# A change to a kernel

A Trainium2 kernel in raw Bass. Each change is traced through the code before it is run; then its result is given, and at the end why.

## The inputs

From the reference program:

~~~python
D_MODEL = 1024
BATCH = 1
SEQ = 512
DEPTH = 2
GRID_W = 64
CTX_LEN = 256
EPS = 1e-6
POOL_WINDOWS = (2, 4, 8, 16)
POOL_GROUPS = len(POOL_WINDOWS)
POOL_GROUP_DIM = D_MODEL // 8
POOL_WIDTH = POOL_GROUPS * POOL_GROUP_DIM
SGU_HEADS = 4
SGU_HEAD_DIM = D_MODEL // 8
SGU_WIDTH = SGU_HEADS * SGU_HEAD_DIM
CHUNK = 128
AB_IN = 2 * POOL_WIDTH + 3 * SGU_WIDTH
AB_MIX = POOL_WIDTH + SGU_WIDTH
FNET_HEADS = 4
FNET_HEAD_DIM = D_MODEL // 8
FNET_WIDTH = FNET_HEADS * FNET_HEAD_DIM
MLA_HEADS = 8
QK_NOPE = 64
QK_ROPE = 32
V_DIM = 64
Q_LORA = D_MODEL // 4
KV_LORA = D_MODEL // 8
MLA_WIDTH = MLA_HEADS * V_DIM
CD_IN = 2 * FNET_WIDTH + Q_LORA + KV_LORA + QK_ROPE + MLA_WIDTH
CD_MIX = FNET_WIDTH + MLA_WIDTH
ROPE_AXIS = QK_ROPE // 2
ROPE_BASE = 10000.0
Q_BLOCK = 128
ALPHA = (2 * DEPTH) ** 0.25
BETA = (8 * DEPTH) ** -0.25
N_EVEN = (DEPTH + 1) // 2
N_ODD = DEPTH // 2
CHUNK_2 = 64
HEAD_DIM = 64
N_HEADS_TOTAL = D_MODEL // HEAD_DIM
N_HEADS_B = N_HEADS_TOTAL // 4
def setup_inputs(seed=0):
    out = dict(first_inputs(seed))
    for name, value in second_inputs(seed + 1).items():
        if name != "x":
            out[name + "_2"] = value
    return out
def setup_inputs(seed=0):
    import zlib
    import numpy as np
    out = dict(_drawn_inputs(seed))
    spreads = {}
    factors = {'ctx': 8.0,
     'c_ctx': 5.279,
     'ab_b_mod': 8.0,
     'ab_pool_scale': 8.0,
     'ab_sgu_b': 8.0,
     'cd_b_mod': 8.0,
     'cd_q_norm': 8.0,
     'cd_kv_norm': 8.0,
     'cd_w_q_up': 6.632,
     'diff_lambda_k1_2': 8.0,
     'rel_bias_2': 2.681}
    for name, (base, spread) in spreads.items():
        noise = np.random.default_rng([zlib.crc32(name.encode()), seed]).standard_normal(out[name].shape)
        drawn = base * np.exp(spread * noise) if base else spread * noise
        out[name] = __import__('jax').numpy.asarray(drawn.astype(out[name].dtype))
    for name, factor in factors.items():
        out[name] = (out[name] * factor).astype(out[name].dtype)
    return out
~~~

## The kernel

This version passes the check below. Parts that the changes do not touch are left out, as marked.

~~~python
from contextlib import ExitStack
import math
import numpy as np
import concourse.bass as bass
from concourse import mybir
F32 = mybir.dt.float32
F32R = mybir.dt.float32r
ACT = mybir.ActivationFunctionType
ALU = mybir.AluOpType
AX = mybir.AxisListType
P = 128
D = 1024
KT = D // P
L = 512
LC = 256
LA = L + LC
# ... lines 17 to 31 left out
CW = 256
# ... lines 33 to 59 left out
AB_FAST = (2, 3, 8, 9, 4, 5)
AB_ORDER = (((1, "A11", "a"), (6, "S2", "b"), (2, "A12", "a")), ((5, "S1", "c"), (7, "S3", "b"), (3, "S4", "c"), (4, "A22", "b")))
AB_HALF = 384
# ... lines 63 to 87 left out
    def mark(self, event):
        self.count += self.step
        self.values[event] = self.count
        return self.sem, self.step
# ... lines 92 to 102 left out
        self.slots, self.at = list(slots), 0
# ... lines 104 to 112 left out
def weight_plan():
# ... lines 114 to 121 left out
    for ch, columns in enumerate(CD_CHUNKS):
# ... lines 123 to 130 left out
    for layer in range(DEPTH):
        for f in (1, 2):
            if f == 2:
                for c, (_, pieces) in enumerate(MIX_CHUNKS):
# ... lines 135 to 143 left out
def mix_streams():
# ... lines 145 to 147 left out
    for letter, name, items in (("a", "band_scores", bands), ("b", "band_turn", bands), ("d", "diff_scores", diffs),
                                ("e", "diff_weights", diffs), ("f", "diff_turn", diffs)):
        streams[letter] = [(name, i, *item) for i, item in enumerate(items)]
# ... lines 151 to 194 left out
    at = {letter: iter([step for step in steps if engine in MIX_ENGINES[step[0]].split()]) for letter, steps in mix_streams().items()}
    order = [next(at[letter]) for letter in MIX_LETTERS[engine]]
    assert all(next(rest, None) is None for rest in at.values())
# ... lines 198 to 203 left out
def build(nc, A, out):
# ... lines 205 to 209 left out
    with ctx:
        signals = []
        def signal(name, step=1):
            signals.append(Signal(ctx.enter_context(nc.semaphore(name)), step))
            return signals[-1]
        cols_landed, ident_landed = signal("columns_landed", 16), signal("ident_landed", 16)
        x_landed, ctx_landed = [signal(f"x_landed_{i}", 16) for i in range(NT)], signal("ctx_landed", 16)
        ctx_part_landed = [signal(f"ctx_part_landed_{i}", 16) for i in range(4)]
        raw_landed = [signal(f"raw_landed_{i}", 16) for i in range(2)]
        mod_landed = [signal(f"mod_w_landed_{i}", 16) for i in range(8)]
# ... lines 220 to 226 stand in the diff
        lam_landed, dist_landed = signal("lambda_consts_landed", 16), signal("distances_landed", 16)
        stored = signal("stored", 16)
        psum_full = signal("psum_full")
        w_hi_made, silu_c_made, mod_row_made = signal("w_hi_made"), signal("silu_c_made"), signal("mod_row_made")
        scaled_act, h_hi_made, ab_kept = signal("scaled_by_act"), signal("h_hi_made"), signal("ab_kept")
# ... lines 232 to 242 left out
        scale_made, part_made, h_lo_made = signal("one_plus_scale_made"), signal("scaled_by_dve"), signal("h_lo_made")
# ... lines 244 to 249 left out
        fast_rounded, fast_first = signal("fast_tokens_rounded"), signal("fast_first_mixed")
        fast_summed, fast_kept, fast_mixed, fast_t = signal("fast_summed"), signal("fast_product_kept"), signal("fast_weights_mixed"), signal("fast_tokens_mixed")
# ... lines 252 to 254 left out
        consts_set, zeroed, pooled = signal("consts_set"), signal("pool_in_zeroed"), signal("pooled")
# ... lines 256 to 291 left out
        ab_stage = sb(stage_scope, "ab_stage", [P, 4 * AB_HALF])
# ... lines 293 to 326 left out
        ctx_scope, ab = ExitStack(), ExitStack()
# ... lines 328 to 339 left out
        inv_cnt = sb(ab, "inv_count", [P, LA])
        pool_w = sb(ab, "pool_w", [P, 4, P])
        u_gated = sb(ab, "u_gated", [P, 4, LA])
        v_norm = sb(ab, "v_norm", [P, 6, BANK])
        t2_scope = ExitStack()
        t2_room = sb(t2_scope, "t2_hi", [P, 4 * AB_HALF], F32R)
# ... lines 346 to 351 stand in the diff
        ab_tail = ExitStack()
        ab_spare = [(sb(ab_tail, "spare_hi", [P, 2048], F32R), sb(ab_tail, "spare_lo", [P, 2048], F32R)) for _ in range(2)]
        ab_g, ab_b = sb(ab_tail, "g_row", [P, D]), sb(ab_tail, "b_row", [P, D])
        ab_tail.close()
# ... lines 356 to 458 left out
        def by_k(room, at, nk=4):
            return room[:, at * AB_HALF:(at + nk) * AB_HALF].rearrange("p (k n) -> p k n", k=nk)
        x_plain = x_first[:, :, :].rearrange("p a b -> p (a b)")
        ab_t_hi = {5: by_k(t_room, 0), 7: by_k(rows_room, 0), 6: by_k(t2_room, 0)}
        ab_t_lo = {5: [by_k(t_room, 4)], 7: [by_k(rows_room, 4)], 6: [by_k(t_room, 8, 2), by_k(rows_room, 8, 2)]}
        ab_t_plain = {5: [by_k(x_plain, 4)], 7: [by_k(rows_plain, 4)], 6: [by_k(x_plain, 8, 2), by_k(rows_plain, 8, 2)]}
        def ab_block(k_half, half_):
            return [t[:, 4 * k_half:4 * k_half + 4, half_ * AB_HALF:(half_ + 1) * AB_HALF] for t in ab_tokens]
# ... lines 467 to 472 left out
        def ab_parts(name):
            slot, n, nk = {"A1": (0, 0, 8), "A11": (0, 0, 4), "A12": (0, 4, 4), "S1": (0, 8, 4), "S2": (0, 12, 4), "S12": (0, 8, 8),
# ... lines 475 to 513 left out
        def weights(key):
            nk, n = shape_of(CHUNK[key])
# ... lines 516 to 537 left out
        def rows_of(hd):
            return slice(32 * ROPE_AT[hd % 4], 32 * ROPE_AT[hd % 4] + 32)
# ... lines 540 to 545 left out
        work_order = [("xs", 0, 0), ("xs", 0, 1), ("xc", 0), ("xs", 1, 0), ("xs", 1, 1), ("xs", 2, 0), ("xs", 2, 1), ("xc", 1), ("xs", 3, 0), ("xs", 3, 1), ("xc", 2), ("xc", 3)]
# ... lines 547 to 553 left out
        work_number = {event: i for i, event in enumerate(work_order)}
        def work_tile(event):
            return work[work_number[event] % 3]
        def work_free(event):
# ... lines 558 to 561 left out
            if was[0] == "stage":
                return fast_summed["ab", len(AB_FAST) - 1, "end"]
# ... lines 564 to 569 left out
            return h_lo_made[was]
# ... lines 571 to 575 left out
        def sync_program(sp):
            loaded = [0]
            def raws_to(end):
                while loaded[0] < min(end + 1, len(PLAN)):
                    c = loaded[0]
                    name, layer, kind, c0, n, _ = PLAN[c]
                    nk, width = shape_of(c)
                    if kind == "rows":
                        src = A[name][layer][c0:c0 + 2 * P, :]
                    elif kind == "latents":
                        src = A[name][layer][c0:c0 + L, LATENTS:LATENTS + LATENT_N]
                    elif kind == "pieces":
                        src = A[name][layer][:, c0[-1][0]:c0[-1][0] + c0[-1][1]]
                    elif name == "ab_w_in":
                        src = None
                    else:
                        src = A[name][layer][:, c0:c0 + n]
                    dst = raw[c % 2][:, 0:nk * width].rearrange("p (k n) -> p k n", k=nk)
                    if c > 1:
                        before = key_of[c - 2]
                        if before[0] == "mod":
                            sp.wait_ge(*psum_full["modp", before[1]])
                        else:
                            sp.wait_ge(*w_lo_made[before])
                    if kind == "pieces" and len(c0) == 2:
                        first_piece = A[name][layer][:, c0[0][0]:c0[0][0] + P]
                        sp.dma_start(dst[:, :, 0:P], first_piece.rearrange("(k p) n -> p k n", p=P)).then_inc(*raw_landed[c % 2].mark(("first", c)))
                        dst = dst[:, :, P:CW]
                    src = A["l_ab_w_in"][c0 // CW].rearrange("p (k n) -> p k n", k=KT) if src is None else src.rearrange("(k p) n -> p k n", p=P)
                    sp.dma_start(dst, src).then_inc(*raw_landed[c % 2].mark(c))
                    loaded[0] += 1
# ... lines 607 to 610 left out
            for p in range(4):
# ... lines 612 to 614 left out
                if p == 0:
                    raws_to(1)
                for c in ((0,), (), (1,), (2, 3))[p]:
                    at = slice(2 * c * LC, (2 * c + 2) * LC)
# ... lines 619 to 625 left out
            def late(m):
                s = m % 3 if m < 12 else 0
                before = 8 + m - (1 if m > 12 else 3)
                sp.wait_ge(*psum_full["modp", before + (before < 20 and not before % 2) if m > 2 else 7])
# ... lines 630 to 637 stand in the diff
            sp.dma_start(pool_w[:, :, :], A["ab_pool_w"][0].rearrange("g c d -> c g d")).then_inc(*pool_w_landed.mark("all"))
            late(3)
            late(4)
            raws_to(4)
            late(5)
            late(6)
            late(7)
# ... lines 645 to 662 stand in the diff
            sp.dma_start(sgu_b[:, :, :], A["ab_sgu_b"][0].partition_broadcast(P)).then_inc(*sgu_b_landed.mark("all"))
            raws_to(CHUNK["ab_out", 0] + 2)
            plain_tokens()
            raws_to(CHUNK["ab_out", 0] + 3)
            sp.wait_ge(*h_lo_made["sgu", 3, 1])
            sp.dma_start(ab_g[:, :], A["ab_ln_g"][0].partition_broadcast(P)).then_inc(*g_row_landed.mark("ab"))
            sp.dma_start(ab_b[:, :], A["ab_ln_b"][0].partition_broadcast(P)).then_inc(*b_row_landed.mark("ab"))
            raws_to(CHUNK["cd_in", 0] + 5)
# ... lines 671 to 676 left out
            for i in range(4):
                if i == 2:
                    raws_to(CHUNK["cd_in", 0] + 6)
# ... lines 680 to 685 left out
            raws_to(CHUNK["cd_in", 0] + 6)
# ... lines 687 to 690 left out
            raws_to(CHUNK["cd", 0] + 5)
            sp.wait_ge(*h_lo_made["attn", NT - 1])
            sp.dma_start(cd_g[:, :], A["cd_ln_g"][0].partition_broadcast(P)).then_inc(*g_row_landed.mark("cd"))
            sp.dma_start(cd_b[:, :], A["cd_ln_b"][0].partition_broadcast(P)).then_inc(*b_row_landed.mark("cd"))
            sp.dma_start(pre_g[:, :], A["ffn1_pre_g_2"][0].partition_broadcast(P)).then_inc(*pre_g_landed.mark("cd"))
            def gains(s, layer):
                g = A["mix_post_g_2"] if s[0] == "mix" else A[f"ffn{s[1]}_post_g_2"]
                sp.dma_start(post_g[:, :], g[layer].partition_broadcast(P)).then_inc(*post_g_landed.mark(s))
                if s[0] == "mix":
                    sp.wait_ge(*psum_full["bv", s, 4 * NT - 1])
                if s != ("ffn", 2, DEPTH - 1):
# ... lines 702 to 704 left out
                    sp.dma_start(pre_g[:, :], after.partition_broadcast(P)).then_inc(*pre_g_landed.mark(s))
            before = None
            for layer in range(DEPTH):
                for s in (("ffn", 1, layer), ("mix", layer), ("ffn", 2, layer)):
                    begin = CHUNK["mix_in", layer, 0] if s[0] == "mix" else CHUNK["gate", s[1], layer, 0]
                    if s[0] == "ffn":
                        raws_to(begin + 4)
                        sp.wait_ge(*residual["scaled", before or "cd", NT - 1])
                        gains(s, layer)
                    if s[0] == "mix":
                        raws_to(begin + 3)
                        sp.wait_ge(*psum_full["y", before, NT - 1])
                        sp.dma_start(band_bias[:, :, :], A["l_band_bias"][layer].rearrange("h q k -> q h k")).then_inc(*band_landed.mark(layer))
                        sp.dma_start(far[:, :], A["l_far_bias"][layer].partition_broadcast(P)).then_inc(*band_landed.mark(layer))
# ... lines 719 to 721 left out
                        raws_to(begin + 4)
                        sp.dma_start(sub_g[:, :], A["diff_subln_g_2"][layer].partition_broadcast(P)).then_inc(*lam_landed.mark(layer))
                        for i, name in enumerate(("q1", "k1", "q2", "k2")):
                            sp.dma_start(lam[:, i, :], A[f"diff_lambda_{name}_2"][layer].partition_broadcast(P)).then_inc(*lam_landed.mark(layer))
                        raws_to(CHUNK[s, 3])
                        sp.wait_ge(*weighed["sum", s, 4 * NT - 1])
                        gains(s, layer)
                    before = s
            raws_to(len(PLAN))
# ... lines 731 to 737 left out
        def tensor_program(pe):
# ... lines 739 to 862 left out
            def values_part(p):
# ... lines 864 to 866 left out
                for k in (2 * p, 2 * p + 1):
                    pe.wait_ge(*h_lo_made["xs", p, k % 2])
# ... lines 869 to 874 left out
            def ctx_values_part(p):
                w = weights(("ab_in", 6))
                pe.wait_ge(*h_lo_made["xc", p])
# ... lines 878 to 957 left out
            def fast_products(q, part):
                key, banks = fast_ab[q], fast_banks.setdefault(q, {})
                for product, name, to in AB_ORDER[part]:
# ... lines 961 to 976 left out
                    if q == 0 and product > 3:
                        pe.wait_ge(*fast_t["ab", "lo", product])
# ... lines 979 to 1025 left out
            def ab_ready(k):
                pe.wait_ge(*h_lo_made[("pool", k, 0) if k < 4 else ("sgu", k - 4, 0)])
# ... lines 1028 to 1487 left out
        def scalar_program(act):
# ... lines 1489 to 1499 left out
            def split_hi(key):
                c = CHUNK[key]
                nk, n = shape_of(c)
# ... lines 1503 to 1658 left out
            def tokens_rounded():
                act.wait_ge(*fast_t["ab", "mixed"])
                for product in (6, 5, 7):
                    for i, plain in enumerate(ab_t_plain[product]):
                        nk = 4 // len(ab_t_plain[product])
# ... lines 1664 to 1674 left out
            def first_sums(q):
                key = fast_ab[q]
                act.wait_ge(*fast_first[key])
                hi, _, plain = ab_parts("S12")
# ... lines 1679 to 1682 left out
            def fast_first_half(q):
# ... lines 1684 to 1689 left out
                hi, _, plain = ab_parts("S34")
# ... lines 1691 to 1876 left out
            def ffn(f, layer, before, more):
# ... lines 1878 to 1888 left out
                def hi_blocks(key, name):
                    if name == "A1":
                        act.wait_ge(*raw_landed[CHUNK[key] % 2][CHUNK[key]])
                        act.wait_ge(*psum_full["used", slot_before[key]])
                        dst = w_split[slot_of[key]][0][:, 0:2 * L].rearrange("p (k n) -> p k n", k=KT)
                        src = raw[CHUNK[key] % 2][:, :].rearrange("p (k n) -> p k n", k=KT)[:, :, 0:P]
                    else:
                        dst, src = fast_weights(key, "A22")[0], fast_block(key, 1, 1)
                    act.activation(dst, src, ACT.Copy).then_inc(*w_hi_made.mark((key, name)))
                def hi_mixed(key, name):
                    act.wait_ge(*(fast_first if name in ("S1", "S2") else fast_mixed)[key, name])
                    dst, _, src = fast_weights(key, name)
                    act.activation(dst, src, ACT.Copy).then_inc(*w_hi_made.mark((key, name)))
# ... lines 1902 to 1915 left out
                act.wait_ge(*fast_t["mixed", s])
                for i in range(4):
                    act.activation(t_hi[:, i, :, :], t_plain[:, i, :, :], ACT.Copy).then_inc(*fast_rounded.mark((s, i)))
# ... lines 1919 to 1958 left out
            def mixing(layer, before):
                s = ("mix", layer)
                def put(c0, half_, off, n):
                    dst, scale = feature[c0]
# ... lines 1963 to 2068 left out
        def vector_program(dve):
            def split_lo(key):
                c = CHUNK[key]
                nk, n = shape_of(c)
                hi, lo = split_tiles(key)
                dve.wait_ge(*w_hi_made[key])
                dve.tensor_tensor(lo[:, 0:nk * n], raw[c % 2][:, 0:nk * n], hi[:, 0:nk * n].bitcast(F32),
                                  ALU.subtract).then_inc(*w_lo_made.mark(key))
# ... lines 2077 to 2079 left out
            def split_first(key, rest):
# ... lines 2081 to 2083 left out
                dve.tensor_tensor(lo[:, at], raw[c % 2][:, at], hi[:, at].bitcast(F32),
                                  ALU.subtract).then_inc(*w_lo_made.mark(key if rest else (key, "first")))
            def split_columns(key, j):
# ... lines 2087 to 2089 left out
                dve.tensor_tensor(lo, whole, hi.bitcast(F32), ALU.subtract).then_inc(*w_lo_made.mark(key if j else (key, "first")))
            def split_piece(c, i):
# ... lines 2092 to 2095 left out
                dve.tensor_tensor(lo[:, at], raw[CHUNK[key] % 2][:, at], hi[:, at].bitcast(F32),
                                  ALU.subtract).then_inc(*w_lo_made.mark(key if i == 3 else (key, i)))
            def split_lo_of(event, o, src, hi):
                dve.wait_ge(*h_hi_made[event])
                dve.tensor_tensor(o, src, hi.bitcast(F32), ALU.subtract).then_inc(*h_lo_made.mark(event))
# ... lines 2101 to 2103 left out
            def mod_turn(n):
                dst, name, ch = mods(n)
# ... lines 2106 to 2112 left out
                m.then_inc(*mod_made.mark(("sum", n)))
                freed[event] = mod_made["sum", n]
                dve.wait_ge(*mod_made["sum", n])
                dve.tensor_tensor(out_, out_, col(name, 2 * ch, 2).unsqueeze(2).broadcast_to([P, 2, 2]), ALU.add).then_inc(*mod_made.mark(n))
            def late_turns(numbers):
                dst, name, ch = mods(numbers[0])
# ... lines 2119 to 2123 left out
                m.then_inc(*mod_made.mark(("sum", numbers[-1])))
                freed[event] = mod_made["sum", numbers[-1]]
                dve.wait_ge(*mod_made["sum", numbers[-1]])
                dve.tensor_tensor(dst[:, at, :], dst[:, at, :], col(name, 2 * ch, n).unsqueeze(2).broadcast_to([P, n, 2]), ALU.add).then_inc(
                    *mod_made.mark(numbers[-1]))
            def turn(kind, t, hi, lo, off, scale, shift):
# ... lines 2130 to 2136 left out
                m.then_inc(*part_made.mark(("sum", event)))
                freed[event] = part_made["sum", event]
                dve.wait_ge(*part_made["sum", event])
# ... lines 2140 to 2143 left out
            def layer_norm(s, t, tile, grow, g_row):
# ... lines 2145 to 2171 left out
                if s == "cd":
# ... lines 2173 to 2175 left out
                    dve.scalar_tensor_tensor(out=tile, in0=tile, scalar=stat("ln", i, 12, 13), in1=g_row[:, :], op0=ALU.subtract,
# ... lines 2177 to 2195 left out
            def turn_lo(s, t):
                for h in range(2):
                    event = ("rt", s, t, h)
                    ks, at = slice(4 * h, 4 * h + 4), slice(t * P, (t + 1) * P)
                    split_lo_of(event, main_lo[:, ks, at], full(event).rearrange("p (k n) -> p k n", k=4), main_hi[:, ks, at])
                    freed[event] = h_lo_made[event]
            def last_add(t):
                dve.wait_ge(*residual["x", LAST, t - 1])
                for h in range(2):
                    sl = slice(h * BANK, (h + 1) * BANK)
# ... lines 2206 to 2209 left out
                for h in range(2):
                    sl = slice(h * BANK, (h + 1) * BANK)
                    dve.scalar_tensor_tensor(out=X[:, t, sl], in0=wide[0][:, sl], scalar=stat("rms", t, 2, 3), in1=X[:, t, sl], op0=ALU.mult,
                                             op1=ALU.add).then_inc(*residual.mark(("x", LAST, t, h)))
            def residual_add(s, t):
# ... lines 2215 to 2218 left out
                if t == 0:
                    dve.wait_ge(*post_g_landed[s])
# ... lines 2221 to 2227 left out
            def down(s, nk, sink, more=True, split_ff=None):
                first_chunk, chunks = CHUNK[s, 0], nk // 2
# ... lines 2230 to 2254 left out
            def features(p):
# ... lines 2256 to 2258 left out
                dve.tensor_scalar(scale1[:, 2 * p:2 * p + 2, :], mod_ab[:, 8 + 2 * p:10 + 2 * p, :], 1.0, None, ALU.add).then_inc(*scale_made.mark(("ab", p)))
                event, k = ("xs", p, 1), 2 * p + 1
# ... lines 2261 to 2264 left out
                dve.tensor_scalar(w[:, :], x_turned[:, k, :], scale1[:, k, 0:1], mod_ab[:, k, 0:1], ALU.mult, ALU.add).then_inc(*part_made.mark(("sum", event)))
                if p == 0:
                    split_first(("ab_in", 6), False)
                dve.wait_ge(*part_made["sum", event])
                for j in range(2):
                    split_lo_of(("xs", p, j), ab_lo[0][:, 2 * p + j, :], work_tile(("xs", p, j))[:, :], ab_hi[0][:, 2 * p + j, :])
# ... lines 2271 to 2273 left out
                    split_first(("ab_in", 0), True)
                for c in ((0,), (), (1,), (2, 3))[p]:
                    event, ks = ("xc", c), slice(2 * c, 2 * c + 2)
# ... lines 2277 to 2282 stand in the diff
                dve.wait_ge(*psum_full["v", 7, t])
                for i, ps in zip(heads, places):
                    m = dve.bn_stats(stat("v", i, 0, 6), ps)
                m.then_inc(*v_stats.mark((t, 0)))
                dve.wait_ge(*v_stats[t, 0])
                for i in heads:
                    m = dve.bn_aggr(stat("v", i, 6, 8), stat("v", i, 0, 6))
# ... lines 2290 to 2295 stand in the diff
                m.then_inc(*v_normed.mark(t))
                freed["v", 6, t] = freed["v", 7, t] = v_normed[t]
# ... lines 2298 to 2310 stand in the diff
                dve.tensor_tensor(t1, t1, b11, ALU.subtract)
                for i in range(2):
                    at = slice(2 * i, 2 * i + 2)
                    dve.tensor_tensor(t2[i], t3[:, at, :], b11[:, at, :], ALU.add).then_inc(*fast_t.mark(("ab", "T2", i)))
                for i in range(2):
                    at = slice(2 * i, 2 * i + 2)
# ... lines 2317 to 2330 stand in the diff
                dve.tensor_tensor(lo, by_k(ab_stage, 0), hi.bitcast(F32), ALU.subtract).then_inc(*fast_t.mark(("ab", "lo", 4)))
            def first_parts(q):
                key = fast_ab[q]
                s1, s2 = (ab_parts(name)[2] for name in ("S1", "S2"))
# ... lines 2335 to 2338 left out
                dve.tensor_tensor(s2, s1, fast_block(key, 0, 0), ALU.subtract).then_inc(*fast_first.mark(key))
# ... lines 2340 to 2342 left out
                dve.tensor_tensor(lo, src, hi.bitcast(F32), ALU.subtract).then_inc(*w_lo_made.mark((key, "A1")))
            def first_rests(q):
                key = fast_ab[q]
                hi, lo, plain = ab_parts("S12")
                dve.wait_ge(*w_hi_made[key, "S12"])
                dve.tensor_tensor(lo, plain, hi.bitcast(F32), ALU.subtract).then_inc(*w_lo_made.mark((key, "S12")))
            def last_parts(q):
# ... lines 2350 to 2352 left out
                dve.tensor_tensor(s4, fast_block(key, 1, 0), fast_block(key, 1, 1), ALU.subtract)
                dve.tensor_tensor(s3, fast_block(key, 0, 0), fast_block(key, 0, 1), ALU.subtract).then_inc(*fast_mixed.mark((key, "S3")))
# ... lines 2355 to 2358 left out
                dve.tensor_tensor(lo, fast_block(key, 1, 1), hi.bitcast(F32), ALU.subtract).then_inc(*w_lo_made.mark((key, "A22")))
                hi, lo, plain = ab_parts("S34")
                dve.wait_ge(*w_hi_made[key, "S34"])
                dve.tensor_tensor(lo, plain, hi.bitcast(F32), ALU.subtract).then_inc(*w_lo_made.mark(key))
            def half_sums(q):
                dve.wait_ge(*fast_kept["ab", q, "5"])
                for name in ("6", "5"):
# ... lines 2366 to 2371 stand in the diff
                dve.wait_ge(*psum_full["fast", "ab", q, 3])
                dve.tensor_tensor(ab_places(q)[0], ab_stages("6"), full(event, AB_HALF), ALU.add).then_inc(*fast_summed.mark(("ab", q, "12")))
                freed[event] = fast_summed["ab", q, "12"]
            def last_block(q):
                times = AB_FAST[q] in (4, 5)
# ... lines 2377 to 2381 left out
                if times:
                    rest = ab_target(q)[:, AB_HALF:]
                    dve.wait_ge(*silu_made["fast", "ab", AB_FAST.index(AB_FAST[q] + 4), "rest"])
                    dve.wait_ge(*fast_summed["ab", q, "21"])
                    dve.tensor_tensor(rest, rest, ab_stage[:, AB_HALF:], ALU.mult).then_inc(*fast_summed.mark(("ab", q, "end")))
            def first_block(q):
                event, at = ("fast", "ab", q, "a"), slice(0, AB_HALF)
                dve.wait_ge(*silu_made["fast", "ab", AB_FAST.index(AB_FAST[q] + 4), "first"])
                dve.wait_ge(*psum_full["fast", "ab", q, 2])
                dve.tensor_tensor(ab_target(q)[:, at], ab_target(q)[:, at], full(event, AB_HALF), ALU.mult).then_inc(*fast_summed.mark(("ab", q, "11")))
                freed[event] = fast_summed["ab", q, "11"]
            def fast_first_half(q):
# ... lines 2394 to 2396 left out
                if AB_FAST[q] in (4, 5):
                    first_block(q)
            def fast_second_half(q):
                half_sums(q)
                if q + 1 < len(AB_FAST):
                    first_parts(q + 1)
                middle_blocks(q)
                if q + 1 < len(AB_FAST):
# ... lines 2405 to 2408 left out
            for step in AB_STEPS:
# ... lines 2410 to 2413 left out
                    split_at(CHUNK["ab_in", step[1]])
                elif kind == "turned":
                    late_turns(step[1:])
# ... lines 2417 to 2428 stand in the diff
                kind, g, r = event
                off, n = RANGES[r]
                w = work_tile(event)[:, 0:n]
                dve.wait_ge(*work_free(event))
                dve.wait_ge(*psum_full[event])
                if kind == "pool":
                    dve.scalar_tensor_tensor(out=w, in0=full(event, n), scalar=col("ab_pool_scale", g), in1=silu_ga[:, g, off:off + n],
                                             op0=ALU.mult, op1=ALU.mult).then_inc(*part_made.mark(event))
                    freed[event] = part_made[event]
                    return
                dve.tensor_tensor(w.rearrange("p (q i) -> p q i", i=P), full(event, n).rearrange("p (q i) -> p q i", i=P),
                                  sgu_b[:, g, :].unsqueeze(1).broadcast_to([P, n // P, P]), ALU.add).then_inc(*part_made.mark(("biased", event)))
                freed[event] = part_made["biased", event]
                dve.wait_ge(*part_made["biased", event])
                dve.tensor_tensor(w, w, u_gated[:, g, off:off + n], ALU.mult).then_inc(*part_made.mark(event))
# ... lines 2444 to 2448 left out
            for n, event in enumerate(AB_MID):
                if event == ("sgu", 0, 0):
                    split_at(CHUNK["ab_out", 1])
                    dve.wait_ge(*fast_summed["ab", len(AB_FAST) - 1, "end"])
# ... lines 2453 to 2509 left out
            def fold_tokens(hd):
                near, away = f_in[:, hd, 0:2 * P], f_in[:, hd, 2 * P:]
                dve.wait_ge(*cd_kept["cd", hd // 2, hd % 2])
                dve.tensor_tensor(f_fh[:, hd, :], near, away, ALU.subtract)
# ... lines 2514 to 2516 left out
                dve.tensor_tensor(away[:, P:], near[:, 0:P], near[:, P:], ALU.subtract).then_inc(*f_folded.mark(hd))
# ... lines 2518 to 2593 left out
            def fnet_gate(g):
# ... lines 2595 to 2597 left out
                dve.tensor_tensor(work_tile(event)[:, :], full(event), silu_fg[:, g, :], ALU.mult).then_inc(*part_made.mark(event))
# ... lines 2599 to 2638 left out
            for t in range(NT):
# ... lines 2640 to 2643 left out
                dve.tensor_tensor(wv, full(event).rearrange("p (k n) -> p k n", k=4), silu_dg[:, :, t * P:(t + 1) * P],
                                  ALU.mult).then_inc(*part_made.mark(event))
# ... lines 2646 to 2660 left out
            def ffn(f, layer, before, more):
# ... lines 2662 to 2671 left out
                def mix_tokens():
                    def block(k_half, half_):
                        return [t[:, 4 * k_half:4 * k_half + 4, half_ * quarter:(half_ + 1) * quarter].bitcast(F32) for t in (main_hi, main_lo)]
                    t1, t2, t3, t4 = [t_plain[:, i, :, :] for i in range(4)]
                    b11, b21 = [wide[i][:, :].rearrange("p (k n) -> p k n", k=4) for i in range(2)]
                    dve.wait_ge(*h_lo_made["rt", before, NT - 1, 1])
                    for dst, b in ((t1, block(0, 1)), (b11, block(0, 0)), (t3, block(1, 1)), (b21, block(1, 0))):
                        m = dve.tensor_tensor(dst, b[0], b[1], ALU.add)
                    m.then_inc(*fast_t.mark(("plain", s)))
                    dve.wait_ge(*fast_t["plain", s])
                    dve.tensor_tensor(t3, t3, t1, ALU.subtract).then_inc(*fast_t.mark(("T3", s)))
                    dve.wait_ge(*fast_t["T3", s])
                    dve.tensor_tensor(t1, t1, b11, ALU.subtract)
                    split_at(CHUNK["gate", f, layer, 1])
                    dve.tensor_tensor(t2, t3, b11, ALU.add).then_inc(*fast_t.mark(("T2", s)))
                    dve.wait_ge(*fast_t["T2", s])
                    dve.tensor_tensor(t4, b21, t2, ALU.subtract).then_inc(*fast_t.mark(("mixed", s)))
                def lo_blocks(key, name):
                    dve.wait_ge(*w_hi_made[key, name])
                    if name == "A1":
                        dst, hi = [w_split[slot_of[key]][j][:, 0:2 * L].rearrange("p (k n) -> p k n", k=KT) for j in (1, 0)]
                        src = raw[CHUNK[key] % 2][:, :].rearrange("p (k n) -> p k n", k=KT)[:, :, 0:P]
                    else:
                        hi, dst, _ = fast_weights(key, "A22")
                        src = fast_block(key, 1, 1)
                    dve.tensor_tensor(dst, src, hi.bitcast(F32), ALU.subtract).then_inc(*w_lo_made.mark((key, name)))
                def lo_mixed(key, name):
# ... lines 2699 to 2701 left out
                    hi, lo, plain = fast_weights(key, name)
                    dve.tensor_tensor(lo, plain, hi.bitcast(F32), ALU.subtract).then_inc(*w_lo_made.mark(key if name == "S4" else (key, name)))
                def first_mixed(key):
# ... lines 2705 to 2709 left out
                    dve.tensor_tensor(s2, s1, fast_block(key, 0, 0), ALU.subtract).then_inc(*fast_first.mark((key, "S2")))
                def last_mixed(key):
                    s2, s3, s4 = (fast_weights(key, name)[2] for name in ("S2", "S3", "S4"))
                    dve.tensor_tensor(s3, fast_block(key, 0, 0), fast_block(key, 0, 1), ALU.subtract).then_inc(*fast_mixed.mark((key, "S3")))
                    dve.wait_ge(*fast_first[key, "S2"])
                    dve.tensor_tensor(s4, fast_block(key, 1, 0), s2, ALU.subtract).then_inc(*fast_mixed.mark((key, "S4")))
# ... lines 2716 to 2752 left out
                def ff_rest(c):
                    dve.wait_ge(*ff_hi_made["ff", s, c])
                    at = slice(2 * c, 2 * c + 2)
                    dve.tensor_tensor(ff_lo[:, at, :], ff_plain[:, at, :], ff_hi[:, at, :].bitcast(F32), ALU.subtract).then_inc(*ff_lo_made.mark(("ff", s, c)))
# ... lines 2757 to 2760 left out
                for i in range(4):
                    dve.wait_ge(*fast_rounded[s, i])
                    m = dve.tensor_tensor(t_lo[:, i, :, :], t_plain[:, i, :, :], t_hi[:, i, :, :].bitcast(F32), ALU.subtract)
                m.then_inc(*fast_t.mark(("lo", s)))
# ... lines 2765 to 2795 left out
            def mixing(layer, before):
# ... lines 2797 to 2805 left out
                def minus_lambda():
                    dve.wait_ge(*lam_exp[s])
                    dve.tensor_tensor(lam_s[:, 4:5], lam_s[:, 2:3], lam_s[:, 3:4], ALU.subtract).then_inc(*lam_made.mark(("difference", s)))
# ... lines 2809 to 2811 left out
                for step in MIX_ORDER["dve"]:
# ... lines 2813 to 2854 left out
                    elif kind == "diff_scores":
                        _, i, h, t = step
                        width = (t + 1) * P
                        for mp in range(2):
# ... lines 2859 to 2864 left out
                            if mp == 1 and i > 1:
                                dve.wait_ge(*weighed["sum", s, i - 2])
# ... lines 2867 to 2870 left out
                    elif kind == "diff_weights":
# ... lines 2872 to 2882 left out
                        dve.scalar_tensor_tensor(out=w0, in0=w1, scalar=stat("diff", i, 6, 7), in1=w0, op0=ALU.mult,
                                                 op1=ALU.add).then_inc(*weighed.mark(("sum", s, i)))
# ... lines 2885 to 2914 left out
                    elif kind == "stick_cut":
# ... lines 2916 to 2918 left out
                        dve.tensor_tensor(z[:, :], z[:, :], soft[:, :], ALU.subtract).then_inc(*stick_dve.mark(("cut", s, h)))
# ... lines 2920 to 2934 left out
                    elif kind == "assemble_turn":
                        _, t, part = step
                        k0, k1 = ((0, 3), (3, 5))[part]
                        event, n, at = ("ot", s, t, part), k1 - k0, slice(t * P, (t + 1) * P)
                        split_lo_of(event, main_lo[:, k0:k1, at], full(event, n * P).rearrange("p (k n) -> p k n", k=n), main_hi[:, k0:k1, at])
                        freed[event] = h_lo_made[event]
# ... lines 2941 to 2963 left out
        def gpsimd_program(pool):
# ... lines 2965 to 2969 left out
            pool.wait_ge(*consts_set["half"])
            pool.wait_ge(*psum_full["modp", 7])
            pool.memset(pooled_in[:, :, :], 0.0).then_inc(*zeroed.mark("all"))
# ... lines 2973 to 2979 stand in the diff
                src, width, span, side = pooled_in[:, g, :], LA + 3 * HALO, 1, 0
                while span < window:
                    width -= span
                    dst = sums[:, side, :]
                    pool.tensor_tensor(dst[:, 0:width], src[:, 0:width], src[:, span:span + width], ALU.add).then_inc(*pooled.mark(("sum", g, span)))
                    pool.wait_ge(*pooled["sum", g, span])
# ... lines 2986 to 2992 stand in the diff
                i = {"ab_x": 0, "ab_c": 4, "cd": 6}[s] + t
                rsqrt(("ln", s, t), stat("ln", i, 14, 15), stat("ln", i, 13, 14), 1)
            for step, s, t in AB_TAIL:
# ... lines 2996 to 3123 left out
    A = {n: nc.dram_tensor(f"in_{n}", a.shape, mybir.dt.from_np(a.dtype), kind="ExternalInput").ap()
         for n, a in arrays.items()}
# ... lines 3126 to 3129 left out
~~~

## The check

Each version is built for the chip and then run in the instruction-level simulator with its race detector on. The run must end, and the outputs must be finite and agree with the reference within bounds. A version can fail by a data race, a semaphore race, a deadlock, NaN or inf, wrong values, a read of memory that it has not written, or a refusal by the build. The simulator fills memory that was never written with NaN and refuses most reads of bytes that still belong to an earlier tile.

## Change 1, to the kernel above

~~~diff
--- before.py
+++ after.py
@@ -220,7 +220,7 @@
         late_landed = [signal(f"late_mod_landed_{i}", 16) for i in range(3)]
         pool_w_landed, sgu_w_landed, sgu_b_landed = (signal(f"{n}_landed", 16) for n in ("pool_w", "sgu_w", "sgu_b"))
         pre_g_landed = signal("pre_g_landed", 16)
-        count_landed, post_g_landed = signal("inv_count_landed", 16), signal("post_g_landed", 16)
+        count_landed, post_g_landed = [signal(f"inv_count_landed_{i}", 16) for i in range(2)], signal("post_g_landed", 16)
         g_row_landed, b_row_landed = signal("g_row_landed", 16), signal("b_row_landed", 16)
         dft_d_landed, dft_l_landed, mla_landed = (signal(f"{n}_landed", 16) for n in ("dft_d", "dft_l", "mla"))
         band_landed, stick_landed = signal("band_bias_landed", 16), signal("stick_consts_landed", 16)
@@ -346,6 +346,7 @@
         t2_scope.close()
         sgu_wT = sb(ab, "sgu_wT", [P, 4, P])
         sgu_b = sb(ab, "sgu_b", [P, 4, P])
+        counts_of = [u_gated[:, 3, :] if g % 2 else inv_cnt[:, :] for g in range(4)]
         late_w = [t[:, 0:3, :].rearrange("p a b -> p (a b)")[:, 0:KT * CW].rearrange("p (k n) -> p k n", n=CW) for t in (u_gated, silu_ga)]
         late_w.append(late_sums[:, :, :])
         ab.close()
@@ -630,8 +631,8 @@
                 w, c0 = LATE_MOD[m]
                 sp.dma_start(late_w[s], mod_chunk(w, c0)).then_inc(*late_landed[s].mark(m))
             def inv_count(g):
-                sp.wait_ge(*(pooled[g - 1] if g else psum_full["modp", 8 + 11]))
-                sp.dma_start(inv_cnt[:, :], A["k_inv_count"][g].partition_broadcast(P)).then_inc(*count_landed.mark(g))
+                sp.wait_ge(*(pooled[g - 2] if g > 1 else psum_full["modp", 7 if g else 8 + 11]))
+                sp.dma_start(counts_of[g], A["k_inv_count"][g].partition_broadcast(P)).then_inc(*count_landed[g % 2].mark(g))
             raws_to(3)
             for m in range(3):
                 late(m)
@@ -645,18 +646,17 @@
             raws_to(5)
             for m in range(8, 12):
                 late(m)
+            inv_count(1)
             inv_count(0)
             late(12)
             raws_to(6)
-            for m in range(13, 15):
-                late(m)
+            late(13)
+            inv_count(2)
+            late(14)
+            inv_count(3)
             raws_to(7)
             late(15)
-            inv_count(1)
-            raws_to(8)
-            inv_count(2)
             raws_to(9)
-            inv_count(3)
             raws_to(CHUNK["ab_out", 0])
             sp.wait_ge(*psum_full["fast", "ab", len(AB_FAST) - 1, 6])
             sp.dma_start(sgu_wT[:, :, :], A["l_sgu_turned"]).then_inc(*sgu_w_landed.mark("all"))
@@ -2277,6 +2277,16 @@
                     split_lo_of(event, ab_lo[1][:, ks, :], work_tile(event)[:, :].rearrange("p (k n) -> p k n", k=2), ab_hi[1][:, ks, :])
             for p in range(4):
                 features(p)
+            def plain_half(n):
+                dst, (hi, lo) = ((ab_t_plain[5][0], ab_block(0, 1)), (by_k(x_plain, 0), ab_block(0, 0)), (ab_t_plain[7][0], ab_block(1, 1)),
+                                 (by_k(ab_stage, 0), ab_block(1, 0)))[n // 2]
+                at = slice(2 * (n % 2), 2 * (n % 2) + 2)
+                if n == 0:
+                    dve.wait_ge(*scaled_act["xs", 3, 0])
+                    dve.wait_ge(*scaled_act["xc", 3])
+                    dve.wait_ge(*part_made["sum", ("xs", 3, 1)])
+                    dve.wait_ge(*h_lo_made["xc", 3])
+                dve.tensor_tensor(dst[:, at, :], hi[:, at, :].bitcast(F32), lo[:, at, :].bitcast(F32), ALU.add).then_inc(*fast_t.mark(("ab", "plain")))
             def v_norms(t):
                 heads = [4 * t + hd for hd in range(4)]
                 places = [full(("v", 6 + hd // 2, t), P, hd % 2 * P + v_place(6 + hd // 2, t)) for hd in range(4)]
@@ -2290,6 +2300,7 @@
                 m.then_inc(*v_stats.mark((t, 1)))
                 dve.wait_ge(*v_stats[t, 1])
                 bias_variance(("v", t), v_stat(t, 7), 1.0)
+                plain_half(t)
                 dve.wait_ge(*rsqrt_made["v", t])
                 for hd, i, ps in zip(range(4), heads, places):
                     m = dve.tensor_scalar(v_norm[:, t, hd * P:(hd + 1) * P], ps, stat("v", i, 6, 7), stat("v", i, 8, 9), ALU.subtract, ALU.mult)
@@ -2298,13 +2309,8 @@
             def mix_tokens():
                 (t1,), (t3,), t2 = ab_t_plain[5], ab_t_plain[7], ab_t_plain[6]
                 b11, b21 = by_k(x_plain, 0), by_k(ab_stage, 0)
-                dve.wait_ge(*scaled_act["xs", 3, 0])
-                dve.wait_ge(*scaled_act["xc", 3])
-                dve.wait_ge(*part_made["sum", ("xs", 3, 1)])
-                dve.wait_ge(*h_lo_made["xc", 3])
-                for dst, b in ((t1, ab_block(0, 1)), (b11, ab_block(0, 0)), (t3, ab_block(1, 1)), (b21, ab_block(1, 0))):
-                    m = dve.tensor_tensor(dst, b[0].bitcast(F32), b[1].bitcast(F32), ALU.add)
-                m.then_inc(*fast_t.mark(("ab", "plain")))
+                plain_half(6)
+                plain_half(7)
                 dve.wait_ge(*fast_t["ab", "plain"])
                 dve.tensor_tensor(t3, t3, t1, ALU.subtract).then_inc(*fast_t.mark(("ab", "T3")))
                 dve.wait_ge(*fast_t["ab", "T3"])
@@ -2317,14 +2323,13 @@
                     dve.wait_ge(*fast_t["ab", "T2", i])
                     m = dve.tensor_tensor(b21[:, at, :], b21[:, at, :], t2[i], ALU.subtract)
                 m.then_inc(*fast_t.mark(("ab", "mixed")))
-            def tokens_rest():
-                for product in (6, 5, 7):
-                    dve.wait_ge(*fast_rounded["ab", product])
-                    nk = 4 // len(ab_t_lo[product])
-                    for i, (lo, plain) in enumerate(zip(ab_t_lo[product], ab_t_plain[product])):
-                        hi = ab_t_hi[product][:, nk * i:nk * i + nk, :]
-                        m = dve.tensor_tensor(lo, plain, hi.bitcast(F32), ALU.subtract)
-                    m.then_inc(*fast_t.mark(("ab", "lo", product)))
+            def tokens_rest(product):
+                dve.wait_ge(*fast_rounded["ab", product])
+                nk = 4 // len(ab_t_lo[product])
+                for i, (lo, plain) in enumerate(zip(ab_t_lo[product], ab_t_plain[product])):
+                    hi = ab_t_hi[product][:, nk * i:nk * i + nk, :]
+                    m = dve.tensor_tensor(lo, plain, hi.bitcast(F32), ALU.subtract)
+                m.then_inc(*fast_t.mark(("ab", "lo", product)))
             def last_rest():
                 hi, lo = ab_block(0, 1)
                 dve.wait_ge(*fast_rounded["ab", 4])
@@ -2366,6 +2371,8 @@
                     dve.tensor_tensor(ab_stages(name), ab_stages(name), ab_stages("1"), ALU.add).then_inc(*fast_summed.mark(("ab", q, "half", name)))
             def middle_blocks(q):
                 dve.wait_ge(*fast_summed["ab", q, "half", "5"])
+                if AB_FAST[q] == 9:
+                    dve.wait_ge(*pooled[3])
                 dve.wait_ge(*fast_kept["ab", q, "67"])
                 dve.tensor_tensor(ab_places(q)[2], ab_stages("5"), ab_stages("67"), ALU.add).then_inc(*fast_summed.mark(("ab", q, "22")))
                 event = ("fast", "ab", q, "c")
@@ -2417,12 +2424,14 @@
                 elif kind == "mix":
                     mix_tokens()
                 elif kind == "rounded":
-                    tokens_rest()
+                    tokens_rest(6)
                 elif kind == "last_rounded":
                     last_rest()
                 elif kind == "first_parts":
                     first_parts(0)
                     first_rests(0)
+                    tokens_rest(5)
+                    tokens_rest(7)
                 elif kind == "fast":
                     (fast_second_half if step[2] else fast_first_half)(step[1])
             def mid_product(event):
@@ -2973,7 +2982,7 @@
             for t in (step[1] for step in AB_STEPS if step[0] == "vn"):
                 rsqrt(("v", t), v_stat(t, 8), v_stat(t, 7), 4)
             for g, window in enumerate(POOL_WINDOWS):
-                pool.wait_ge(*count_landed[g])
+                pool.wait_ge(*count_landed[g % 2][g])
                 pool.wait_ge(*ab_kept["ab", 1, 1, 1])
                 if g:
                     pool.wait_ge(*pooled[g - 1])
@@ -2986,7 +2995,7 @@
                     src, side, span = dst, 1 - side, 2 * span
                 for r, (off, n) in enumerate(RANGES):
                     o, a = PAD_OFF[r] - window // 2, pooled_in[:, g, PAD_OFF[r]:PAD_OFF[r] + n]
-                    pool.tensor_tensor(src[:, o:o + n], src[:, o:o + n], inv_cnt[:, off:off + n], ALU.mult).then_inc(*pooled.mark(("mean", g, r)))
+                    pool.tensor_tensor(src[:, o:o + n], src[:, o:o + n], counts_of[g][:, off:off + n], ALU.mult).then_inc(*pooled.mark(("mean", g, r)))
                     pool.wait_ge(*pooled["mean", g, r])
                     pool.tensor_tensor(a, src[:, o:o + n], a, ALU.subtract).then_inc(*pooled.mark(g))
             def ln_deviation(s, t):
~~~

### Trace

1. The diff, hunk by hunk.
- Semaphores: `count_landed` becomes two, `inv_count_landed_0` and `inv_count_landed_1`.
- `counts_of`: odd g uses `u_gated[:, 3, :]`, even g uses `inv_cnt`.
- `inv_count(g)`: new waits, destination and semaphore parity.
- SP order: `inv_count(1)` before `inv_count(0)`, `inv_count(2)` after `late(13)`, `inv_count(3)` after `late(14)`, `raws_to(8)` folded into `raws_to(9)`.
- DVE: new `plain_half(n)`, halves 0 to 5 inside `v_norms(t)`, halves 6 and 7 in `mix_tokens`, whose four waits move to n == 0.
- `tokens_rest(product)`: 6 at "rounded", 5 and 7 after `first_rests(0)`.
- `middle_blocks`: a wait on `pooled[3]` when `AB_FAST[q] == 9`, that is q = 3.
- Pool: waits `count_landed[g % 2][g]` and reads `counts_of[g]`.

2. Semaphore values of the counts. Semaphore 1 gets 16 from g = 1 and 32 from g = 3; semaphore 0 gets 16 from g = 0 and 32 from g = 2. Could the increments of two DMAs mix, so that a wait for 16 is met by parts of both? The Trainium skill's DMA page warns of just this for DMAs in flight that share a semaphore. `inv_count(2)` waits for `pooled[0]`, whose producer already waited for 16 on semaphore 0. `inv_count(3)` waits for `pooled[1]`, which comes after the wait for 16 on semaphore 1. One DMA per semaphore is in flight, and the loads of g = 0 and g = 1, which may overlap, use different semaphores.

3. Overwrite of a count buffer. g = 2 overwrites `inv_cnt`, last read by the mean product of g = 0. That product is followed by `pool.wait_ge(*pooled["mean", g, r])`, and then by the subtraction that marks `pooled.mark(g)`. The last r gives the value waited for, so every mean read of g = 0 is finished. g = 3 over `u_gated[:, 3, :]` is the same with `pooled[1]`.

4. Is `u_gated[:, 3, :]` free when g = 1 lands? A row is LA = 768 words, so group 3 is words 2304 to 3071. `late_w[0]` takes the first KT*CW = 2048 words of groups 0 to 2, so late loads do not touch it. Former tenants of that address are in omitted lines. The load stands after `late(11)` on SP, whose wait is modp 16 (8 + 11 - 3), later than the modp 7 named by the new line; `late(0)` writes other words of the same tensor behind modp 7.

5. When is group 3 written as a result? `last_block` uses `ab_target(q)[:, AB_HALF:]` against `ab_stage[:, AB_HALF:]`, which is 3 × 384 = 1152 words, so a target has 1536 words: two groups. For chunk 9 these are presumably groups 2 and 3; `ab_target` itself is left out. The block "22" is written by DVE in `middle_blocks` after the new `dve.wait_ge(*pooled[3])`, and the blocks "12" and "21" follow on the same queue. The skill calls the VectorE queue strict FIFO, so the wait holds them back. The only early write is the first 384 words ("first"), which falls in group 2. Chunk 8 (q = 2) has the other pair, and chunks 4 and 5 come later on DVE.

6. Does dropping `inv_count(0)` from first place unguard `sums`? `late_sums` is late slot 2, last used by m = 11, modp 19. Pool's g = 0 still waits for `count_landed[0][0]`, whose DMA waited for modp 8 + 11 = 19. g = 1 waits for `pooled[0]`. The earlier landing of g = 1 opens nothing.

7. Deadlock on SP. `inv_count(2)` now blocks `late(14)` and `raws_to(7)` on `pooled[0]`. What does `pooled[0]` need? The v rsqrts, count 0, and `ab_kept["ab", 1, 1, 1]`. Before that SP has passed `raws_to(6)`, which waits for the lo split of chunk 4. By the fast order, index 4 is `("ab_in", 2)`, split in `last_parts(0)`; the ten ab_in chunks sit before `ab_out`, with 6 and 0 early and the six fast ones at 4 to 9. So DVE is already in fast q = 0, past the vn steps, and pool's rsqrts are served. Chunk 1 and its weights were loaded earlier. No printed dependence leads from chunk 1 to late 14 or raw 7.

8. `inv_count(3)` needs `pooled[1]`: count 1 was issued before, so pool proceeds. DVE at q = 3 needs `pooled[3]`; its count is issued before `raws_to(7)`, which is the very load of chunk 9. Pool in its g loop waits for nothing from q = 3. The new wait therefore has no path back to itself.

9. `plain_half` indices. n = 0, 1 write t1 (`x_plain` blocks 4 to 7), n = 2, 3 b11 (blocks 0 to 3), n = 4, 5 t3 in `rows_plain`, n = 6, 7 b21 in `ab_stage`. `at` is 0:2, then 2:4. Sources are blocks (0,1), (0,0), (1,1), (1,0), exactly the removed pairs. All eight halves occur if the vn steps run t = 0 to 5, as v_norm's six tiles and 24 heads suggest.

10. The removed waits: `scaled_act` xs 3 0, `scaled_act` xc 3, `part_made` sum xs 3 1, `h_lo_made` xc 3. All four now stand at n == 0, ahead of the first write. They protect the turned x and context that these rooms held, and the reads of `ab_hi`/`ab_lo`. Could waiting at vn 0 hang? `features(3)` precedes it on DVE, and the ACT part feeds those same features. A further tenant of `rows_plain` between vn 4 and "mix" would lie in unseen lines; none is printed. `ab_stage` is still first written at the old place.

11. `fast_t` marks: "plain" is marked eight times, and the stored value is the last. `dve.wait_ge(*fast_t["ab", "plain"])` therefore requires all eight increments, from one engine, before T3 reads. That matters because the skill says program order does not make a DVE read-after-write safe; here the wait does.

12. `tokens_rest`: PE for q = 0 takes products 1, 6, 2, then 5, 7, 3, 4, so 6 is the first to need a lo. Moving 5 and 7 behind `first_rests(0)` could hang if `w_hi_made[key, "S12"]` needed their lo. ACT's `first_sums` waits for `fast_first[key]`, marked in `first_parts`. In `tokens_rounded` the printed wait is "mixed". PE waits for `fast_t["ab","lo",product]` by name, so the shifted counts follow. Plains 5 and 7 stay in `x_plain` and `rows_plain`, not in `ab_stage`, which ACT reuses.

13. Operand legality: pool reads SBUF only, and `u_gated[:, 3, :]` is [P, 768] F32 like `inv_cnt`; the slice `off:off + n` fits.

14. Weighing. No fault shows. The riskiest access is the count DMA into `u_gated[:, 3, :]`, closed by `dve.wait_ge(*pooled[3])` at its end and by the SP order after `late(11)` at its beginning. The residual risk is an unseen tenant of group 3 or `rows_plain`, which would give a data race. The forecast is that the version passes.

Verdict before the run: it passes the check (chance of passing: 80 in 100).

### Result

The version passed the check. It also gave the right result on a Trainium2 chip.

## Why change 1 passed

A near version failed with a semaphore race:

~~~text
SemaphoreRace: SP (I-120) increments semaphore 128:inv_count_landed from 48 to 64 and is not ordered after Pool (I-28602)'s wait for it >= 48, which can be met by SP (I-116) (incremented it to 48) and also by this update: on hardware the wait may pass after either.
~~~

From that version to this one (the hunks that bear on the fault; 3 others are left out):

~~~diff
--- before.py
+++ after.py
@@ -221,5 +221,5 @@
         pool_w_landed, sgu_w_landed, sgu_b_landed = (signal(f"{n}_landed", 16) for n in ("pool_w", "sgu_w", "sgu_b"))
         pre_g_landed = signal("pre_g_landed", 16)
-        count_landed, post_g_landed = signal("inv_count_landed", 16), signal("post_g_landed", 16)
+        count_landed, post_g_landed = [signal(f"inv_count_landed_{i}", 16) for i in range(2)], signal("post_g_landed", 16)
         g_row_landed, b_row_landed = signal("g_row_landed", 16), signal("b_row_landed", 16)
         dft_d_landed, dft_l_landed, mla_landed = (signal(f"{n}_landed", 16) for n in ("dft_d", "dft_l", "mla"))
@@ -633,5 +633,5 @@
             def inv_count(g):
                 sp.wait_ge(*(pooled[g - 2] if g > 1 else psum_full["modp", 7 if g else 8 + 11]))
-                sp.dma_start(counts_of[g], A["k_inv_count"][g].partition_broadcast(P)).then_inc(*count_landed.mark(g))
+                sp.dma_start(counts_of[g], A["k_inv_count"][g].partition_broadcast(P)).then_inc(*count_landed[g % 2].mark(g))
             raws_to(3)
             for m in range(3):
@@ -2982,5 +2983,5 @@
                 rsqrt(("v", t), v_stat(t, 8), v_stat(t, 7), 4)
             for g, window in enumerate(POOL_WINDOWS):
-                pool.wait_ge(*count_landed[g])
+                pool.wait_ge(*count_landed[g % 2][g])
                 pool.wait_ge(*ab_kept["ab", 1, 1, 1])
                 if g:
~~~

The change lets two count loads be in flight at once: `inv_count(1)` no longer waits for `pooled[0]`, and each later load waits only for `pooled[g - 2]`. The place that could most easily break is the completion count.

In the near version all four loads marked one `inv_count_landed`. Load 3 waited for `pooled[1]`, load 2 for `pooled[0]`, and nothing ordered load 3 after Pool's wait for load 2. The message says so: SP's increment "from 48 to 64" is not ordered after Pool's wait for `>= 48`, which either update can meet. That pair is likely loads 2 and 3, in the order 1, 0, 2, 3.

Here `count_landed[g % 2].mark(g)` gives each parity its own semaphore. Load 2 follows `pooled[0]`, which Pool marks after its wait for 16 on semaphore 0; load 3 follows `pooled[1]` likewise. So one load per semaphore is in flight. The deciding rule comes from the message and from the Trainium skill's DMA page: one semaphore per in-flight slot, since partial completions of two DMAs can fill one count.

The bytes are kept by the same waits, and for `u_gated[:, 3, :]` at the end by `dve.wait_ge(*pooled[3])` when `AB_FAST[q] == 9`. The chip run gave the right result.

The trace in hindsight. Step 2 decided it: it asked whether two loads' increments mix and closed it with `pooled[0]` and `pooled[1]`, the near version's fault.

Step 4 misreads one number: for m = 11 `before` is 16, which is even and below 20, so `late(11)` waits for modp 17, not 16; its conclusion stands, since 17 is also later than 7. Recounted: 768-word rows, group 3 at 2304 to 3071, 2048 late words, 16 then 32 per semaphore, eight "plain" marks.

Step 5 rested on a guess ("presumably groups 2 and 3", `ab_target` left out). Step 7 rested on the unprinted `PLAN` order and wait lists, step 9 on the six vn steps, steps 4 and 10 on unseen tenants. The result settles these as far as the check and one chip run reach: no race, no deadlock.

Step 14 named the bytes of group 3 as riskiest; the near failure lay in the semaphore instead.

To carry over. When a load that was serialised is issued earlier so that two DMAs can be in flight, check that each has its own completion semaphore, or that every increment which a wait on a shared semaphore did not count is ordered after that wait or after the increments that it counted.
